# A change to a kernel

A Trainium2 kernel in raw Bass. Each change is traced through the code before it is run; then its result is given, and at the end why.

## The inputs

From the reference program:

~~~python
D_MODEL = 1024
BATCH = 1
SEQ = 256
DEPTH = 2
GDN_HEADS = 4
GDN_DK = 128
GDN_DV = 128
CONV_WIDTH = 4
GDN_CHUNK = 64
ATT_HEADS = 4
ATT_DH = 128
IDX_HEADS = 4
IDX_DH = 64
TOPK_MAX = 256
Q_BLOCK = 128
GLA_HEADS = 4
GLA_DK = D_MODEL // 2 // GLA_HEADS
GLA_DV = D_MODEL // GLA_HEADS
GLA_RANK = 16
GLA_TAU = 16.0
GLA_CHUNK = 64
N_GROUPS = 4
EXPERTS_PER_GROUP = 8
N_EXPERTS = N_GROUPS * EXPERTS_PER_GROUP
TOP_K_EXPERTS = 2
D_EXPERT = 512
MOE_BLOCK = 128
ROPE_THETA = 10000.0
EPS = 1e-6
GDN_QK = GDN_HEADS * GDN_DK
GDN_V = GDN_HEADS * GDN_DV
ATT_W = ATT_HEADS * ATT_DH
EVEN_SPLITS = [GDN_QK, GDN_QK, GDN_V, GDN_V, GDN_HEADS, GDN_HEADS,
               ATT_W, ATT_W, ATT_W, IDX_HEADS * IDX_DH, IDX_DH, IDX_HEADS]
EVEN_IN = int(sum(EVEN_SPLITS))
EVEN_MIX = GDN_V + ATT_W
ODD_SPLITS = [GLA_HEADS * GLA_DK, GLA_HEADS * GLA_DK, GLA_HEADS * GLA_DV,
              GLA_HEADS * GLA_DV, GLA_RANK]
ODD_IN = int(sum(ODD_SPLITS))
ODD_MIX = GLA_HEADS * GLA_DV
def setup_inputs(seed=0):
    out = dict(first_inputs(seed))
    for name, value in second_inputs(seed + 1).items():
        if name != "x":
            out[name + "_2"] = value
    return out
def setup_inputs(seed=0):
    import zlib
    import numpy as np
    out = dict(_drawn_inputs(seed))
    spreads = {}
    factors = {'norm_mix': 3.481,
     'norm_ffn': 2.97,
     'gdn_dt_bias': 8.0,
     'gdn_out_norm': 7.42,
     'gla_b_gate2': 4.635,
     'gla_out_norm': 8.0,
     'router_group_b': 8.0,
     'router_exp_b': 6.865,
     'hawk_norm_2': 6.181,
     'hawk_gate_a_b_2': 8.0,
     'hawk_gate_x_b_2': 8.0,
     'hawk_mem_norm_2': 8.0,
     'nsa_norm_2': 8.0,
     'nsa_pe_k_2': 8.0,
     'nsa_pe_v_2': 12.903,
     'nsa_mem_norm_2': 8.0,
     'final_norm_2': 7.961}
    for name, (base, spread) in spreads.items():
        noise = np.random.default_rng([zlib.crc32(name.encode()), seed]).standard_normal(out[name].shape)
        drawn = base * np.exp(spread * noise) if base else spread * noise
        out[name] = jnp.asarray(drawn.astype(out[name].dtype))
    for name, factor in factors.items():
        out[name] = (out[name] * factor).astype(out[name].dtype)
    return out
~~~

## The kernel

This version passes the check below. Parts that the changes do not touch are left out, as marked.

~~~python
from contextlib import ExitStack
import numpy as np
import concourse.bass as bass
from concourse import mybir
F32 = mybir.dt.float32
I32 = mybir.dt.int32
U32 = mybir.dt.uint32
ALU = mybir.AluOpType
ACT = mybir.ActivationFunctionType
AX = mybir.AxisListType
P = 128
T = 256
TT = T // P
D = 1024
KD = D // P
# ... lines 16 to 25 left out
EXPERTS = 32
GROUPS = 4
PER_GROUP = EXPERTS // GROUPS
# ... lines 29 to 35 stand in the diff
SLOPES_NSA = np.exp2(-8.0 * np.arange(1, 17) / 16).astype(np.float32)
DIL = ((128, 1), (512, 4), (2048, 16))
NSA_H = 16
HD = 64
CMP_BLOCK = 32
# ... lines 41 to 44 left out
C_IDENT = 0
# ... lines 46 to 51 left out
C_IOTA = C_CAUSAL + TT * T
C_INV = C_IOTA + EXPERTS
C_GRP = C_INV + 64 + 32
C_HEAD = C_GRP + EXPERTS
C_ANY = C_HEAD + 8
# ... lines 57 to 63 stand in the diff
def constants():
    a = np.zeros((P, C_END), np.float32)
    r, c = np.arange(P)[:, None], np.arange(P)[None, :]
# ... lines 67 to 73 left out
    d = np.zeros((P, CD_END), np.float32)
    for t in range(TT):
# ... lines 76 to 80 left out
        for n, ok in enumerate(kinds):
            d[:, (n * TT + t) * T:(n * TT + t + 1) * T] = np.where(ok, dist, FAR)
        end = np.arange(NCMP)[None, :] * CMP_STRIDE + CMP_BLOCK - 1
        cd = (i - end).astype(np.float32)
        a[:, C_ANY + t] = (cd >= 0).any(axis=1)
        far = np.where(cd >= 0, cd, FAR).astype(np.float32)
        for h in range(NSA_H):
            at = CD_CMP + ((h % 2) * TT + t) * 128 + (h // 2) * 16
            d[:, at:at + NCMP] = SLOPES_NSA[h] * far
            d[:, at + NCMP] = SLOPES_NSA[h] * np.float32(FAR)
            if t == TT - 1:
                d[:, CD_NSA + h * T:CD_NSA + (h + 1) * T] = SLOPES_NSA[h] * np.where(dist >= 0, dist, FAR).astype(np.float32)
# ... lines 93 to 101 stand in the diff
        a[:, at:at + dim // 2] = 1.0 / (np.float32(ROPE_THETA) ** (np.arange(0, dim, 2, dtype=np.float32) / np.float32(dim)))
    return a, d
class Signal:
    def __init__(self, sem):
        self.sem, self.n, self.start = sem, 0, 0
    def up(self, k=1):
        self.n += k
        return self.sem
    def at(self, k):
        return self.start + k
# ... lines 112 to 138 left out
def program(nc, A, consts, dists, out, last_stage=None):
    with ExitStack() as ctx, ExitStack() as end:
        names = {}
        def sb(stack, name, shape, dt=F32):
            names[name] = names.get(name, 0) + 1
            return stack.enter_context(nc.sbuf_tensor(name if names[name] == 1 else f"{name}_{names[name]}", shape, dt))
        def sem(name):
            return ctx.enter_context(nc.semaphore(name))
# ... lines 147 to 150 left out
        kc = sb(ctx, "kc", [P, C_END])
# ... lines 152 to 157 left out
        bank = [ctx.enter_context(nc.psum_tensor(f"bank{i}", [P, 512], F32)) for i in range(8)]
        expert_out = nc.dram_tensor("expert_out", (EXPERTS * CAP, D), F32, kind="Internal").ap()
        gate_rows = nc.dram_tensor("gate_rows", (2, EXPERTS, T), F32, kind="Internal").ap()
        ident = kc[:, C_IDENT:C_IDENT + P]
        ones = kc[:, C_ONES:C_ONES + P]
        triu = kc[:, C_TRIU:C_TRIU + P]
        def level(n):
            return kc[:, C_LEVEL + n * P:C_LEVEL + (n + 1) * P]
        far_pairs = kc[:, C_FAR:C_FAR + P]
        causal = kc[:, C_CAUSAL:C_CAUSAL + TT * T].rearrange("p (t s) -> p t s", t=TT)
        iota = kc[:, C_IOTA:C_IOTA + EXPERTS]
# ... lines 169 to 174 stand in the diff
            at, rows = where[name]
            return table[:, at + k0:at + (rows if n is None else k0 + n)]
# ... lines 177 to 248 left out
        for half in range(2):
# ... lines 250 to 263 left out
        for half in range(2):
# ... lines 265 to 309 left out
        gates = [memory_kv, sb(st_first, "gates1", [P, 2, D])]
# ... lines 311 to 335 left out
                xn = sb(st, "xn", [P, TT, D])
# ... lines 337 to 487 left out
        def norm_stage(src, gain, shift, dst, load=None, xn=None):
# ... lines 489 to 491 left out
                    xn = sb(st, "xn", [P, TT, D])
# ... lines 493 to 622 left out
        def to_tokens(dst, at=0, n=512, scale=1.0, src_at=0):
            return lambda pair: [(dst[:, t, at:at + n], pair[t][:, src_at:src_at + n], scale) for t in range(TT)]
        def to_channels(dst, m0, scale=1.0):
# ... lines 626 to 648 left out
                        xn = sb(st, "xn", [P, TT, D])
# ... lines 650 to 1126 left out
        def delta_rule(mixed, conv, za, gates, rn):
            U = TT * H
            with ExitStack() as st:
# ... lines 1130 to 1154 left out
                with ExitStack() as st_d:
# ... lines 1156 to 1161 left out
                    products, masked, turned0 = signal("products_ready"), signal("blocks_masked"), signal("tiles_turned")
# ... lines 1163 to 1165 left out
                    zeros_in, start = signal("expert_rows_cleared"), met.n
                    def halves(t):
                        return [t[:, 4 * b:4 * b + 4, :].rearrange("p u i -> p (u i)") for b in range(2)]
                    with Stage(whole, met) as block:
                        @block.gpsimd
                        def _(pool):
# ... lines 1172 to 1179 stand in the diff
                            nc.scalar.activation(decay[:, :, :], decay[:, :, :], ACT.Exp).then_inc(decayed.up(), 1)
                            nc.scalar.activation(egc, gc, ACT.Exp)
                            nc.scalar.activation(kscale, kscale, ACT.Exp)
                            nc.scalar.activation(qg[:, :, :], qg[:, :, :], ACT.Exp)
                            for b in range(2):
                                act.wait_ge(turned0.sem, turned0.at(b + 1))
                                nc.scalar.copy(halves(inv)[b], bank[1 + b][:, :]).then_inc(x_copied.up(), 1)
                            for n in range(1, LEVELS):
                                for b in range(2):
                                    act.wait_ge(x_ready.sem, x_ready.at(2 * (n - 1) + b + 1))
                                    nc.scalar.copy(halves(step)[b], bank[1 + b][:, :]).then_inc(x_copied.up(), 1)
                        @block.vector
                        def _(dve):
                            nc.vector.tensor_copy(wide[:, :, :], g.unsqueeze(2).to_broadcast([P, U, P])).then_inc(g_ready.up(), 1)
# ... lines 1194 to 1206 left out
                            dve.wait_ge(products.sem, products.at(1))
                            for b in range(2):
                                nc.vector.tensor_tensor(halves(lower)[b], bank[3 + b][:, :], halves(decay)[b], ALU.mult).then_inc(vector_steps.up(), 1)
# ... lines 1210 to 1374 left out
        def routing_stage(layer, st, gate_free, routes, parts, gate_halves, mem, plainT):
# ... lines 1376 to 1380 left out
            index = sb(st, "index", [P, TT, 2, 8], U32)
# ... lines 1382 to 1397 left out
            with Stage(whole, met) as block:
# ... lines 1399 to 1465 left out
                def _(dve):
# ... lines 1467 to 1519 left out
                    nc.vector.tensor_reduce(mostf[:, :], bank[5][:, TT * EXPERTS:(TT + 1) * EXPERTS], AX.X, ALU.max)
                    nc.vector.scalar_tensor_tensor(place[:, :, :], iota.unsqueeze(1).to_broadcast([P, TT, EXPERTS]), float(CAP), placed,
# ... lines 1522 to 1529 stand in the diff
                    dve.wait_ge(vector_steps.sem, vector_steps.n)
                    nc.vector.tensor_tensor(spot[:, :], spotf[:, :], empty[:, :], ALU.add)
# ... lines 1532 to 1540 left out
                    nc.vector.tensor_copy(rows[:, :], bank[6][0:EXPERTS, 0:T]).then_inc(rows_ready.up(), 1)
# ... lines 1542 to 1544 left out
        def experts_stage(layer, gates, xn, gain, shift, parts, gate_halves, taken, mem, final_row, final_row_in, next_gain, next_shift):
            c0 = first[f"experts{layer}"]
            PAIRS = EXPERTS // 2
            def layer_signal(name):
                return signal(f"{name}{layer}")
            with ExitStack() as st:
# ... lines 1551 to 1556 left out
                rows = sb(st, "weight_rows", [EXPERTS, T])
                hid_free = layer_signal("hidden_free")
                after_pair = memory_at[layer]
                bounds = sorted(after_pair)
                plainT, lastT = (taken[:, t, :, :].rearrange("p n d -> p (n d)").rearrange("p (k t) -> p k t", t=T) for t in range(TT))
                scaledT = {"hawk": mem[:, :, :].rearrange("p t d -> p (t d)").rearrange("p (k t) -> p k t", t=T), "nsa": lastT} if mem is not None else {}
# ... lines 1563 to 1569 stand in the diff
                gate_in = [layer_signal(f"gate{q}_in_") for q in range(2)]
                silu_done, gated_done = layer_signal("silu_done"), layer_signal("gated_done")
# ... lines 1572 to 1584 stand in the diff
                total_sums, roots, unused = sums[:, 0:2, :], sums[:, 2:4, :], sums[:, 4, 0:1]
                turned_rows = [taken[:, t, 1, :] for t in range(TT)]
                unscaled_rows = [taken[:, t, 0, :] if layer else x[:, t, :] for t in range(TT)]
                x_added, row_scaled, squared = signal("x_added"), signal("keys_scaled"), signal("heads_squared")
# ... lines 1589 to 1603 stand in the diff
                def chunk_of(e, part):
                    return c0 + 3 * e + part + sum(e >= 2 * pair for pair in bounds)
                def spans(first_pair, last_pair):
                    edges = [first_pair, *bounds, last_pair]
                    return list(zip(edges[:-1], edges[1:]))
                def weights(pair, q):
                    return [slot(chunk_of(2 * pair + q, part)) for part in range(3)]
                def weights_in(pe, pair, i, q, part):
                    c = chunk_of(2 * pair + q, part)
                    pe.wait_ge(landed[c % RING].sem, landed_at[c] - 16 * pair + 16 * i)
                for e in range(EXPERTS):
                    for part in range(3):
                        signalled, n = frees_from[part]
                        freed[chunk_of(e, part)] = (signalled.sem, n(e))
# ... lines 1618 to 1621 left out
                values_ready, memory_kept, memory_scaled = signal("memory_values_ready"), signal("memory_kept"), signal("memory_scaled")
                def memory_products(pe, pair, value_bank, key_bank):
# ... lines 1624 to 1628 left out
                    if n:
                        pe.wait_ge(memory_kept.sem, memory_kept.at(2 * n))
# ... lines 1631 to 1681 left out
                def norm_scalar(act):
# ... lines 1683 to 1690 left out
                    nc.scalar.activation(roots[:, 0:1 + layer, :], total_sums[:, 0:1 + layer, :], ACT.Sqrt, scale=1.0 / D).then_inc(root.up(), 1)
# ... lines 1692 to 1699 left out
                with Stage(whole, met) as block:
# ... lines 1701 to 1704 left out
                    def _(pool):
                        pool.wait_ge(met.sem, start)
                        fullest = pool.value_load(most[0:1, 0:1], min_val=0, max_val=T)
                        with pool.If(fullest > CAP):
                            for q in range(2):
                                pool.dma_start(gate_b[:, q, :], gate_rows[layer, q].partition_broadcast(P)).then_inc(gate_in[q].up(16), 16)
                            flat_rows = gate_rows[layer].rearrange("e t -> (e t)")
                            with pool.Fori(0, PAIRS - 1) as i:
                                for q in range(2):
                                    e = 2 * i + q
                                    pool.wait_ge(hid_free.sem, hid_free.start + 2 + FT * (e + 1))
                                    pool.dma_start(gate_b[:, q, :], flat_rows[bass.ds((e + 2) * T, T)].partition_broadcast(P))\
# ... lines 1717 to 1727 stand in the diff
                                for n in range(2):
                                    pool.indirect_dma_start(taken[:, t, n, :], None, expert_out,
                                                            bass.IndirectOffsetOnAxis(ap=row[:, t, n:n + 1], axis=0)).then_inc(taken_in[t].sem, 16)
                    @block.tensor
# ... lines 1732 to 1803 stand in the diff
                            two_experts(0, 0, True)
# ... lines 1805 to 1811 stand in the diff
                            add_late(1)
                        with pe.Else():
                            pe.wait_ge(zeroed.sem, 1)
# ... lines 1815 to 1817 left out
                            def all_tokens(pair, i):
                                for q in range(2):
                                    e = 2 * i + q
                                    w1, w3, w2 = weights(pair, q)
                                    for part in range(2):
                                        weights_in(pe, pair, i, q, part)
                                    for f in range(FT):
                                        pe.wait_ge(hid_free.sem, hid_free.start + FT * e + f + 1)
# ... lines 1826 to 1829 left out
                                        last.then_inc(hid_ready.sem, 1)
                                    weights_in(pe, pair, i, q, 2)
                                    for f in range(FT):
                                        pe.wait_ge(hid_free.sem, hid_free.start + 2 + FT * e + f + 1)
                                        for t in range(TT):
                                            for half in range(2):
                                                last = nc.tensor.matmul(y[t][half][:, :], hid[:, f, t * P:(t + 1) * P],
                                                                        w2[:, f, half * 512:(half + 1) * 512], start=False, stop=False,
                                                                        skip_group_check=True)
# ... lines 1839 to 1848 left out
                            last.then_inc(summed.sem, 1)
                            pe.wait_ge(sum_steps.sem, 2 * TT)
# ... lines 1851 to 1855 left out
                    def _(act):
# ... lines 1857 to 1859 left out
                        with act.If(fullest > CAP):
                            act.wait_ge(signals["gate_rows_stored"].sem, signals["gate_rows_stored"].n)
                            def all_tokens(i):
                                for q in range(2):
                                    for f in range(FT):
                                        u = FT * (2 * i + q) + f
                                        act.wait_ge(hid_ready.sem, hid_ready.start + u + 1)
                                        act.wait_ge(hid_free.sem, hid_free.start + u + 1)
                                        nc.scalar.activation(act_h[:, f % 2, :], bank[f % 2][:, 0:T], ACT.Silu).then_inc(silu_done.sem, 1)
# ... lines 1869 to 1874 left out
                                    all_tokens(i)
# ... lines 1876 to 1895 stand in the diff
                            for a, b in spans(1, PAIRS - 1):
                                if a in after_pair:
# ... lines 1898 to 1908 stand in the diff
                    def _(dve):
                        fullest = dve.value_load(most[0:1, 0:1], min_val=0, max_val=T)
                        with dve.If(fullest > CAP):
                            nc.vector.memset(zero[:, :], 0.0).then_inc(zeroed.sem, 1)
                            with dve.Fori(0, PAIRS) as i:
                                for q in range(2):
                                    dve.wait_ge(gate_in[q].sem, 16 * (i + 1))
                                    for f in range(FT):
                                        u = FT * (2 * i + q) + f
                                        dve.wait_ge(hid_ready.sem, hid_ready.start + u + 1)
                                        nc.vector.tensor_tensor(gated[:, f % 2, :], bank[2 + f % 2][:, 0:T], gate_b[:, q, :], ALU.mult)\
                                            .then_inc(gated_done.sem, 1)
                                        dve.wait_ge(gated_done.sem, u + 1)
                                        dve.wait_ge(silu_done.sem, u + 1)
                                        nc.vector.tensor_tensor(hid[:, f, :], gated[:, f % 2, :], act_h[:, f % 2, :], ALU.mult).then_inc(hid_free.sem, 1)
                            dve.wait_ge(summed.sem, 1)
                            for t in range(TT):
                                for half in range(2):
                                    cols = slice(half * 512, (half + 1) * 512)
                                    nc.vector.tensor_tensor(taken[:, t, 0, cols], y[t][half][:, :], gates[:, 1, cols], ALU.mult).then_inc(sum_steps.up(), 1)
                            dve.wait_ge(sum_steps.sem, sum_steps.n)
                            nc.vector.tensor_tensor(x[:, :, :], x[:, :, :], taken[:, :, 0, :], ALU.add).then_inc(x_added.sem, TT)
                        with dve.Else():
                            def find_members(e, q):
                                shape = [P, TT, CAP]
# ... lines 1934 to 1944 stand in the diff
                            def add_rows(t):
                                dve.wait_ge(taken_in[t].sem, 16 * 2)
                                for n in range(2):
                                    nc.vector.scalar_tensor_tensor(x[:, t, :], taken[:, t, n, :], gains[:, t, n:n + 1], x[:, t, :],
                                                                   ALU.mult, ALU.add).then_inc(merge_steps.up(), 1)
                                    dve.wait_ge(merge_steps.sem, merge_steps.n)
                            def two_experts(i, peeled, closing=False):
                                for q in range(2):
                                    e = 2 * i + q
                                    if closing and q == 0:
                                        dve.wait_ge(member_ready.sem, EXPERTS)
                                        for late_q in range(2):
# ... lines 1957 to 1977 stand in the diff
                            find_members(1, 1)
                            own_tokens(0, 0)
                            dve.wait_ge(gate_ready.sem, 1)
                            two_experts(0, True)
                            with dve.Fori(1, PAIRS - 1) as i:
                                two_experts(i, False)
                            two_experts(PAIRS - 1, False, True)
# ... lines 1985 to 1991 stand in the diff
                        norm_vector(dve)
        def gla_mixer(mixed):
            DV = D // H
# ... lines 1995 to 1998 left out
            sums = gates[0][:, :, :].rearrange("p a (b n) -> p a b n", b=2)
            with ExitStack() as st:
# ... lines 2001 to 2020 left out
                gate_ready, row_in, squared = signal("silu_gate_ready"), signal("gain_row_in"), signal("heads_squared")
# ... lines 2022 to 2025 left out
                def live(a, n, second):
                    s = 1 << n
                    cols = slice(s, 2 * s) if second else slice(0, s)
                    return a[:, :, :].rearrange("p h (m s) -> p (h m) s", s=2 * s)[:, :, cols]
                with Stage(whole, met) as block:
# ... lines 2031 to 2034 left out
                    def _(pe):
                        def channels(j, m0, m1):
# ... lines 2037 to 2039 left out
                            for m in range(m0, m1):
                                rows = min(P, n - m * P)
# ... lines 2042 to 2053 left out
                        def scores(n):
                            pe.wait_ge(scaled.sem, scaled.at(n + 1))
                            qn, kn = qs[n % 2], ks[n % 2]
                            if n < SMALL:
# ... lines 2058 to 2060 left out
                                for u in range(2 * H):
                                    cols = slice((u // H) * P, (u // H + 1) * P)
                                    last = nc.tensor.matmul(bank[b0 + u // H][:, (u % H) * P:(u % H + 1) * P], kn[:, u % H, cols], qn[:, u % H, cols],
                                                            start=True, stop=True)
                            elif n < LEVELS:
# ... lines 2066 to 2068 left out
                                for u in range(2 * H):
                                    for j0 in range(0, P, 2 * s):
                                        rows = max(s, 32)
# ... lines 2072 to 2320 left out
                                    nc.vector.tensor_tensor(stat[:, w % 3, 0:m, 2], stat[:, w % 3, 0:m, 2], units[w]["gates"],
                                                            ALU.mult).then_inc(vector_steps.up(), 1)
# ... lines 2323 to 2479 left out
        def hawk_layer():
            G = len(DIL)
# ... lines 2482 to 2529 left out
        def nsa_layer():
            G = 2
# ... lines 2532 to 2731 left out
                                step(nc.vector.tensor_tensor(w, w, units[u]["gates"], ALU.mult))
# ... lines 2733 to 2803 left out
        def compress(rows, w2k, w2v, cmp_kT, cmp_v):
# ... lines 2805 to 2807 left out
            G, STEPS = 2, CMP_BLOCK // 2
# ... lines 2809 to 2910 left out
~~~

## The check

Each version is built for the chip and then run in the instruction-level simulator with its race detector on. The run must end, and the outputs must be finite and agree with the reference within bounds. A version can fail by a data race, a semaphore race, a deadlock, NaN or inf, wrong values, a read of memory that it has not written, or a refusal by the build. The simulator fills memory that was never written with NaN and refuses most reads of bytes that still belong to an earlier tile.

## Change 1, to the kernel above

~~~diff
--- before.py
+++ after.py
@@ -29,7 +29,8 @@
 FE = 512
 FT = FE // P
 LEVELS = 7
-CAP = 64
+CAP = 32
+NQ = P // CAP
 GLA_TAU = 16.0
 ROPE_THETA = 10000.0
 SLOPES_DIL = np.exp2(-8.0 * np.arange(1, 13) / 12).astype(np.float32)
@@ -57,7 +58,8 @@
 C_SLOT = C_ANY + TT
 C_FAR = C_SLOT + CAP
 C_SPOT = C_FAR + P
-C_END = C_SPOT + 2
+C_FOLD = C_SPOT + 2
+C_END = C_FOLD + CAP
 CD_NSA = 3 * TT * T
 CD_CMP = CD_NSA + 16 * T
 CD_END = CD_CMP + TT * 16 * 16
@@ -93,9 +95,10 @@
     a[:, C_HEAD:C_HEAD + 8] = np.arange(P)[:, None] // 16 == (np.arange(8)[None, :] % 2) * 4 + np.arange(8)[None, :] // 2
     a[:, C_FAR:C_FAR + P] = r // 16 < c // 16
     a[::32, C_PICK] = 1.0
-    a[:, C_SPOT] = 2 * (np.arange(P) % CAP) + np.arange(P) // CAP
+    a[:, C_SPOT] = NQ * (np.arange(P) % CAP) + np.arange(P) // CAP
     a[:, C_SPOT + 1] = np.arange(P) % CAP
     a[:, C_SLOT:C_SLOT + CAP] = 1 + np.arange(CAP)
+    a[:, C_FOLD:C_FOLD + CAP] = r % CAP == np.arange(CAP)[None, :]
     a[:, C_IOTA:C_IOTA + EXPERTS] = np.arange(EXPERTS)
     a[:, C_GRP:C_GRP + EXPERTS] = np.arange(EXPERTS) // PER_GROUP
     for at, dim in ((C_INV, 128), (C_INV + 64, IDX_DH)):
@@ -169,6 +172,7 @@
         group_of = kc[:, C_GRP:C_GRP + EXPERTS]
         pick = kc[:, C_PICK:C_PICK + 1]
         slot_number = kc[:, C_SLOT:C_SLOT + CAP]
+        fold = kc[:, C_FOLD:C_FOLD + CAP]
         head_of = kc[:, C_HEAD:C_HEAD + 8]
         def col(name, k0=0, n=None):
             table, where = (colA, COL_A) if name in COL_A else (colB, COL_B)
@@ -1172,8 +1176,7 @@
                             pool.wait_ge(consts_in.sem, consts_in.n)
                             pool.wait_ge(met.sem, start)
                             zeros = causal[:, 1, 0:P].unsqueeze(1).to_broadcast([P, D // P, P])
-                            for n in range(EXPERTS * CAP // P):
-                                pool.dma_start(expert_out[n * P:(n + 1) * P, :].rearrange("r (c n) -> r c n", n=P), zeros).then_inc(zeros_in.up(16), 16)
+                            pool.dma_start(expert_out[(EXPERTS - 2) * CAP:, :].rearrange("r (c n) -> r c n", n=P), zeros[0:2 * CAP]).then_inc(zeros_in.up(16), 16)
                         @block.scalar
                         def _(act):
                             act.wait_ge(diff.sem, diff.at(1))
@@ -1522,8 +1525,8 @@
                                                    ALU.mult, ALU.add).then_inc(vector_steps.up(), 1)
                     dve.wait_ge(vector_steps.sem, vector_steps.n)
                     nc.vector.tensor_copy(most[:, :], mostf[:, :])
-                    nc.vector.tensor_scalar(spotf[:, :], iota, float(2 * CAP), kc[:, C_SPOT:C_SPOT + 1], ALU.mult, ALU.add)
-                    nc.vector.tensor_scalar(empty[:, :], bank[5][:, TT * EXPERTS:(TT + 1) * EXPERTS], kc[:, C_SPOT + 1:C_SPOT + 2], float(4 * EXPERTS * CAP),
+                    nc.vector.tensor_scalar(spotf[:, :], iota, float(NQ * CAP), kc[:, C_SPOT:C_SPOT + 1], ALU.mult, ALU.add)
+                    nc.vector.tensor_scalar(empty[:, :], bank[5][:, TT * EXPERTS:(TT + 1) * EXPERTS], kc[:, C_SPOT + 1:C_SPOT + 2], float(2 * NQ * EXPERTS * CAP),
                                             ALU.is_le, ALU.mult)
                     nc.vector.tensor_tensor(choice[:, :, 0:2, :], choice[:, :, 0:2, :], place[:, :, :].unsqueeze(2).to_broadcast([P, TT, 2, EXPERTS]),
                                             ALU.mult).then_inc(vector_steps.up(), 1)
@@ -1563,7 +1566,7 @@
                 with ExitStack() as st_r:
                     routing_stage(layer, st_r, hid_free, (gains, slots, row, most, spot, late_w, rows), parts, gate_halves, mem, plainT)
                 hid_ready, y_done = layer_signal("hidden_ready"), layer_signal("expert_out_ready")
-                room = sb(st, "hidden_room", [P, 3840])
+                room = sb(st, "hidden_room", [P, 3072])
                 gate_b, act_h, gated = (room[:, 512 * n:512 * (n + 1)].rearrange("p (q t) -> p q t", q=2) for n in range(3))
                 hid = room[:, 1536:2560].rearrange("p (f t) -> p f t", f=FT)
                 zero = room[:, 2560:3072]
@@ -1572,13 +1575,15 @@
                 zeroed, summed, sum_steps = layer_signal("zero_ready"), layer_signal("experts_summed"), layer_signal("sum_steps")
                 y = [[bank[4 + 2 * t + half] for half in range(2)] for t in range(TT)]
                 member = sb(st, "member", [P, 2, TT, CAP])
-                own_rows = room[:, 0:512]
-                own = room[:, 512:1536].rearrange("p (q c h s) -> p q c h s", q=2, c=KD // 2, h=2)
-                own_silu = room[:, 1536:2048].rearrange("p (q f) -> p q f", q=2)
-                own_hid = room[:, 2048:2304]
-                own_hidT = room[:, 2304:2816].rearrange("p (q f s) -> p q f s", q=2, f=FT)
-                own_y = room[:, 2816:3840].rearrange("p (q n) -> p q n", q=2)
-                gate_h = sb(st, "gate_halves", [P, 512])
+                QC = D // NQ
+                own_rows = room[:, 0:QC]
+                own = room[:, 256:768].rearrange("p (q c h s) -> p q c h s", q=2, c=KD // NQ, h=NQ)
+                own_up = room[:, 768:1280]
+                own_side = room[:, 1280:1792]
+                own_silu = room[:, 1792:1920]
+                own_hidT = room[:, 1920:2176].rearrange("p (q f s) -> p q f s", q=2, f=FT)
+                own_y = room[:, 2176:2688].rearrange("p (q n) -> p q n", q=2)
+                gate_h = sb(st, "gate_quarters", [P, QC])
                 late = sb(st, "late_member", [P, 2, TT, CAP])
                 lateT = sb(st, "late_memberT", [P, 2, T])
                 sums = sb(st, "stat", [P, 5, TT])
@@ -1589,15 +1594,16 @@
                 squares, root, inverse = signal("mean_square_ready"), signal("root_ready"), signal("norm_inverse_ready")
                 normed, tiles_turned = signal("normed"), signal("tiles_turned")
                 late_ready, late_turned, lateT_ready = layer_signal("late_member_ready"), layer_signal("late_member_turned"), layer_signal("late_memberT_ready")
-                gate_ready, late_sum = layer_signal("gate_halves_ready"), layer_signal("late_experts_summed")
-                total = [[bank[0], bank[1]], [bank[7], bank[2]]]
+                gate_ready, late_sum = zeroed, summed
+                total = [[bank[0], bank[1]], [bank[2], bank[3]]]
                 member_ready, sorted_out, rows_copied = layer_signal("member_ready"), layer_signal("tokens_sorted"), layer_signal("own_rows_copied")
                 rows_turned, own_scaled, own_ready = layer_signal("own_rows_turned"), layer_signal("own_tokens_scaled"), layer_signal("own_tokens_ready")
-                own_silu_done, own_hid_done = silu_done, gated_done
-                hid_turned, hidT_ready = layer_signal("own_hidden_turned"), layer_signal("own_hiddenT_ready")
-                y_copied, merge_steps = layer_signal("own_out_copied"), layer_signal("merge_steps")
+                own_silu_done, hidT_ready = silu_done, gated_done
+                up_ready, up_copied, side_copied = layer_signal("own_up_ready"), layer_signal("own_up_copied"), layer_signal("own_side_copied")
+                up_turned, side_turned = layer_signal("own_up_turned"), layer_signal("own_side_turned")
+                y_copied, merge_steps = layer_signal("own_out_copied"), sum_steps
                 taken_in = [layer_signal(f"rows{t}_taken_") for t in range(TT)]
-                y_stored = [layer_signal(f"own_out{q}_stored_") for q in range(2)]
+                y_stored = gate_in
                 start = met.n
                 frees_from = [(hid_ready, lambda e: hid_ready.start + FT * (e + 1)), (hid_ready, lambda e: hid_ready.start + FT * (e + 1)),
                               (y_done, lambda e: y_done.start + e + 1)]
@@ -1717,11 +1723,11 @@
                                         .then_inc(gate_in[q].sem, 16)
                         with pool.Else():
                             pool.wait_ge(signals["expert_rows_cleared"].sem, signals["expert_rows_cleared"].n)
-                            spots = expert_out.rearrange("r (h n) -> (r h) n", h=2)
+                            spots = expert_out.rearrange("r (h n) -> (r h) n", h=NQ)
                             for e in range(EXPERTS - 2):
                                 pool.wait_ge(y_copied.sem, e + 1)
                                 pool.indirect_dma_start(spots, bass.IndirectOffsetOnAxis(ap=spot[:, e:e + 1], axis=0), own_y[:, e % 2, :], None,
-                                                        bounds_check=2 * EXPERTS * CAP - 1, oob_is_err=False).then_inc(y_stored[e % 2].sem, 16)
+                                                        bounds_check=NQ * EXPERTS * CAP - 1, oob_is_err=False).then_inc(y_stored[e % 2].sem, 16)
                             for q in range(2):
                                 pool.wait_ge(y_stored[q].sem, 16 * (PAIRS - 1))
                             for t in range(TT):
@@ -1732,72 +1738,73 @@
                     def _(pe):
                         fullest = pe.value_load(most[0:1, 0:1], min_val=0, max_val=T)
                         with pe.If(fullest <= CAP):
-                            halves = [slice(0, CAP), slice(CAP, 2 * CAP)]
+                            quarters = [slice(h * CAP, (h + 1) * CAP) for h in range(NQ)]
                             def sort_tokens(e, q):
                                 pe.wait_ge(member_ready.sem, e + 1)
                                 for t in range(TT):
-                                    for half in range(2):
-                                        last = nc.tensor.matmul(bank[0][halves[half], :], member[:, q, t, :],
-                                                                xn[:, t, half * 512:(half + 1) * 512], start=(t == 0), stop=(t == TT - 1))
+                                    for h in range(NQ):
+                                        last = nc.tensor.matmul(bank[0][quarters[h], 0:QC], member[:, q, t, :],
+                                                                xn[:, t, h * QC:(h + 1) * QC], start=(t == 0), stop=(t == TT - 1))
                                 last.then_inc(sorted_out.sem, 1)
                             def turn_tokens(e):
                                 pe.wait_ge(rows_copied.sem, e + 1)
-                                for c in range(KD // 2):
+                                for c in range(KD // NQ):
                                     last = nc.tensor.transpose(bank[1][:, c * P:(c + 1) * P], own_rows[:, c * P:(c + 1) * P], ident)
                                 last.then_inc(rows_turned.sem, 1)
+                            def products(dst, q, w):
+                                for k in range(KD):
+                                    last = nc.tensor.matmul(dst[quarters[k % NQ], :], own[:, q, k % 2, k // 2, :], w[:, k, :], start=(k < NQ), stop=(k >= KD - NQ))
+                                return last
+                            def turn_hidden(dst, rows):
+                                for f in range(FT):
+                                    last = nc.tensor.matmul(dst[:, f * CAP:(f + 1) * CAP], rows[:, f::FT], fold, start=True, stop=True)
+                                return last
                             def add_late(q):
                                 pe.wait_ge(lateT_ready.sem, 1)
                                 pe.wait_ge(y_copied.sem, EXPERTS - 1 + q)
-                                for t in range(TT):
-                                    for half in range(2):
-                                        last = nc.tensor.matmul(total[t][half][:, :], lateT[halves[half], q, t * P:(t + 1) * P], own_y[halves[half], q, :],
-                                                                start=(q == 0), stop=(q == 1))
-                                        if q == 1:
-                                            last.then_inc(late_sum.sem, 1)
+                                for h in (0, 2, 1, 3):
+                                    for t in range(TT):
+                                        last = nc.tensor.matmul(total[t][h // 2][:, (h % 2) * QC:(h % 2 + 1) * QC], lateT[quarters[h], q, t * P:(t + 1) * P],
+                                                                own_y[quarters[h], q, :], start=(q == 0), stop=(q == 1))
+                                if q == 1:
+                                    last.then_inc(late_sum.sem, 1)
                             def two_experts(pair, i, peeled, closing=False):
                                 for q in range(2):
                                     e = 2 * i + q
                                     w1, w3, w2 = weights(pair, q)
                                     pe.wait_ge(own_ready.sem, e + 1)
-                                    for part, w in enumerate((w1, w3)):
-                                        weights_in(pe, pair, i, q, part)
-                                        for k in range(KD):
-                                            for half in range(2):
-                                                cols = slice(half * FE // 2, (half + 1) * FE // 2)
-                                                last = nc.tensor.matmul(bank[2 + q][halves[half], part * FE // 2:(part + 1) * FE // 2],
-                                                                        own[:, q, k % 4, k // 4, :], w[:, k, cols],
-                                                                        start=(k == 0), stop=(k == KD - 1))
-                                    last.then_inc(hid_ready.sem, FT)
+                                    weights_in(pe, pair, i, q, 0)
+                                    products(bank[2], q, w1).then_inc(up_ready.sem, 1)
                                     if not closing or q == 0:
                                         sort_tokens(e + 1, 1 - q)
+                                    weights_in(pe, pair, i, q, 1)
+                                    products(bank[3], q, w3).then_inc(hid_ready.sem, FT)
+                                    pe.wait_ge(up_copied.sem, e + 1)
+                                    turn_hidden(bank[4], own_up).then_inc(up_turned.sem, 1)
+                                    if not closing or q == 0:
+                                        turn_tokens(e + 1)
+                                    pe.wait_ge(side_copied.sem, e + 1)
+                                    if closing and q == 1:
+                                        pe.wait_ge(lateT_ready.sem, 1)
+                                    turn_hidden(bank[7], own_side).then_inc(side_turned.sem, 1)
+                                    if closing and q == 1:
+                                        add_late(0)
+                                    weights_in(pe, pair, i, q, 2)
+                                    pe.wait_ge(hidT_ready.sem, e + 1)
                                     if closing and q == 0:
                                         pe.wait_ge(late_ready.sem, 1)
-                                        if bounds:
-                                            pe.wait_ge(memory_kept.sem, memory_kept.at(2 * len(bounds)))
                                         for late_q in range(2):
                                             for t in range(TT):
-                                                for half in range(2):
+                                                for h in range(NQ):
                                                     cols = slice(late_q * T + t * P, late_q * T + (t + 1) * P)
-                                                    last = nc.tensor.matmul(bank[7][halves[half], cols], late[:, late_q, t, :], ident, start=True, stop=True)
+                                                    last = nc.tensor.matmul(bank[7][quarters[h], cols], late[:, late_q, t, :], ident, start=True, stop=True)
                                         last.then_inc(late_turned.sem, 1)
-                                    pe.wait_ge(own_hid_done.sem, e + 1)
-                                    if closing and q == 1:
-                                        add_late(0)
-                                    for f in range(FT):
-                                        for half in range(2):
-                                            last = nc.tensor.matmul(bank[4][halves[half], f * CAP:(f + 1) * CAP], own_hid[:, f::FT],
-                                                                    ident[:, halves[half]], start=True, stop=True)
-                                    last.then_inc(hid_turned.sem, 1)
-                                    if not closing or q == 0:
-                                        turn_tokens(e + 1)
-                                    weights_in(pe, pair, i, q, 2)
-                                    pe.wait_ge(hidT_ready.sem, e + 1)
                                     if not peeled:
                                         pe.wait_ge(y_copied.sem, e - 1)
                                     for f in range(FT):
-                                        for half in range(2):
-                                            last = nc.tensor.matmul(bank[5 + q][halves[half], :], own_hidT[:, q, f, :],
-                                                                    w2[:, f, half * 512:(half + 1) * 512], start=(f == 0), stop=(f == FT - 1))
+                                        for h in range(NQ):
+                                            last = nc.tensor.matmul(bank[5 + q][quarters[h], 0:QC], own_hidT[:, q, f, :],
+                                                                    w2[:, f, h * QC:(h + 1) * QC], start=(f == 0), stop=(f == FT - 1))
                                     last.then_inc(y_done.sem, 1)
                             sort_tokens(0, 0)
                             turn_tokens(0)
@@ -1805,7 +1812,7 @@
                             for a, b in spans(1, PAIRS - 1):
                                 if a in after_pair:
                                     memory_products(pe, a, bank[0], bank[7])
-                                    pe.wait_ge(memory_kept.sem, memory_kept.at(2 * bounds.index(a) + 1))
+                                    pe.wait_ge(memory_kept.sem, memory_kept.at(2 * bounds.index(a) + 2))
                                 with pe.Fori(a, b) as i:
                                     two_experts(a, i, False)
                             two_experts(PAIRS - 1, PAIRS - 1, False, True)
@@ -1876,20 +1883,24 @@
                         with act.Else():
                             def copy_rows(e):
                                 act.wait_ge(sorted_out.sem, e + 1)
-                                nc.scalar.copy(own_rows[:, :], bank[0][:, :]).then_inc(rows_copied.sem, 1)
-                            def hidden(e, q):
-                                act.wait_ge(hid_ready.sem, FT * (e + 1))
-                                nc.scalar.activation(own_silu[:, q, :], bank[2 + q][:, 0:FE // 2], ACT.Silu).then_inc(own_silu_done.sem, 1)
+                                nc.scalar.copy(own_rows[:, :], bank[0][:, 0:QC]).then_inc(rows_copied.sem, 1)
+                            def copy_up(e):
+                                act.wait_ge(up_ready.sem, e + 1)
+                                nc.scalar.copy(own_up[:, :], bank[2][:, :]).then_inc(up_copied.sem, 1)
+                            def silu_up(e):
+                                act.wait_ge(up_turned.sem, e + 1)
+                                nc.scalar.activation(own_silu[:, :], bank[4][:, 0:P], ACT.Silu).then_inc(own_silu_done.sem, 1)
                             copy_rows(0)
-                            for half in range(2):
-                                rows = slice(half * CAP, (half + 1) * CAP)
-                                ins = nc.scalar.copy(gate_h[rows, :], gates[rows, 1, half * 512:(half + 1) * 512])
+                            for h in range(NQ):
+                                rows = slice(h * CAP, (h + 1) * CAP)
+                                ins = nc.scalar.copy(gate_h[rows, :], gates[rows, 1, h * QC:(h + 1) * QC])
                             ins.then_inc(gate_ready.sem, 1)
                             def two_experts(i):
                                 for q in range(2):
                                     e = 2 * i + q
-                                    hidden(e, q)
+                                    copy_up(e)
                                     copy_rows(e + 1)
+                                    silu_up(e)
                             two_experts(0)
                             for name in after_pair.values():
                                 scale_memory(act, name)
@@ -1898,11 +1909,13 @@
                                     keep_memory(act, a, bank[0], bank[7])
                                 with act.Fori(a, b) as i:
                                     two_experts(i)
-                            hidden(EXPERTS - 2, 0)
+                            copy_up(EXPERTS - 2)
                             copy_rows(EXPERTS - 1)
+                            silu_up(EXPERTS - 2)
                             act.wait_ge(late_turned.sem, 1)
                             nc.scalar.copy(lateT[:, :, :].rearrange("p q t -> p (q t)"), bank[7][:, :]).then_inc(lateT_ready.sem, 1)
-                            hidden(EXPERTS - 1, 1)
+                            copy_up(EXPERTS - 1)
+                            silu_up(EXPERTS - 1)
                         nc.scalar.activation(unused, ones[:, 0:1], ACT.Sqrt)
                         norm_scalar(act)
                     @block.vector
@@ -1934,11 +1947,11 @@
                                 nc.vector.tensor_tensor(member[:, q], slots[:, :, bass.ds(e, 1)].to_broadcast(shape),
                                                         slot_number.unsqueeze(1).to_broadcast(shape), ALU.is_equal).then_inc(member_ready.sem, 1)
                             def own_tokens(e, q):
-                                tiles = [P, KD // 2, 2, CAP]
+                                tiles = [P, KD // NQ, NQ, CAP]
                                 def tile_columns(a):
-                                    return a.rearrange("p (h c) -> p c h", h=2).unsqueeze(3).to_broadcast(tiles)
+                                    return a.rearrange("p (h c) -> p c h", h=NQ).unsqueeze(3).to_broadcast(tiles)
                                 dve.wait_ge(rows_turned.sem, e + 1)
-                                nc.vector.tensor_tensor(own[:, q], bank[1][:, :].rearrange("p (c h s) -> p c h s", c=KD // 2, h=2),
+                                nc.vector.tensor_tensor(own[:, q], bank[1][:, 0:QC].rearrange("p (c h s) -> p c h s", c=KD // NQ, h=NQ),
                                                         tile_columns(gain), ALU.mult).then_inc(own_scaled.sem, 1)
                                 dve.wait_ge(own_scaled.sem, e + 1)
                                 nc.vector.tensor_tensor(own[:, q], own[:, q], tile_columns(shift), ALU.add).then_inc(own_ready.sem, 1)
@@ -1957,21 +1970,21 @@
                                             ins = nc.vector.tensor_tensor(late[:, late_q], member[:, late_q], late_w[:, :, late_q:late_q + 1].to_broadcast([P, TT, CAP]),
                                                                           ALU.mult)
                                         ins.then_inc(late_ready.sem, 1)
+                                    dve.wait_ge(hid_ready.sem, FT * (e + 1))
+                                    nc.vector.tensor_copy(own_side[:, :], bank[3][:, :]).then_inc(side_copied.sem, 1)
                                     dve.wait_ge(own_silu_done.sem, e + 1)
-                                    nc.vector.tensor_tensor(own_hid[:, :], bank[2 + q][:, FE // 2:], own_silu[:, q, :],
-                                                            ALU.mult).then_inc(own_hid_done.sem, 1)
-                                    dve.wait_ge(hid_turned.sem, e + 1)
-                                    nc.vector.tensor_copy(own_hidT[:, q].rearrange("p f s -> p (f s)"),
-                                                          bank[4][:, 0:FE // 2]).then_inc(hidT_ready.sem, 1)
-                                    if closing and q == 1:
-                                        for t in range(TT):
-                                            add_rows(t)
-                                    else:
+                                    dve.wait_ge(side_turned.sem, e + 1)
+                                    nc.vector.tensor_tensor(own_hidT[:, q].rearrange("p f s -> p (f s)"), bank[7][:, 0:P], own_silu[:, :],
+                                                            ALU.mult).then_inc(hidT_ready.sem, 1)
+                                    if not closing or q == 0:
                                         own_tokens(e + 1, 1 - q)
                                     dve.wait_ge(y_done.sem, e + 1)
                                     if not peeled:
                                         dve.wait_ge(y_stored[q].sem, 16 * i)
-                                    nc.vector.tensor_tensor(own_y[:, q, :], bank[5 + q][:, :], gate_h[:, :], ALU.mult).then_inc(y_copied.sem, 1)
+                                    nc.vector.tensor_tensor(own_y[:, q, :], bank[5 + q][:, 0:QC], gate_h[:, :], ALU.mult).then_inc(y_copied.sem, 1)
+                                    if closing and q == 1:
+                                        for t in range(TT):
+                                            add_rows(t)
                                     if not closing:
                                         find_members(e + 2, q)
                             find_members(0, 0)
@@ -1985,7 +1998,7 @@
                             for t in range(TT):
                                 for half in range(2):
                                     xs = x[:, t, half * 512:(half + 1) * 512]
-                                    dve.wait_ge(late_sum.sem, 2 * t + half + 1)
+                                    dve.wait_ge(late_sum.sem, 1)
                                     ins = nc.vector.tensor_tensor(xs, xs, total[t][half][:, :], ALU.add)
                                 ins.then_inc(x_added.sem, 1)
                         x_added.n += TT
~~~

### Trace

1. Hunks in order.
- `CAP` 64→32, new `NQ` = 4.
- `C_FOLD` adds 32 columns to `kc`; `C_SPOT` becomes `NQ*(p % CAP) + p // CAP`; `fold` is a [128, 32] view.
- Clearing of `expert_out`: one DMA over the last 2*CAP rows.
- Routing: `spotf`, `empty` scaled by `NQ`.
- `room` 3840→3072 columns, views re-cut; `gate_h` [P, 256].
- Signals aliased: `gate_ready, late_sum = zeroed, summed`; `hidT_ready = gated_done`; `merge_steps = sum_steps`; `y_stored = gate_in`. `total` is banks 0, 1, 2, 3.
- Pool: scatter with h=4.
- PE: quarters, `products` into banks 2 and 3, `turn_hidden` into banks 4 and 7, `add_late` re-cut.
- Scalar: `copy_up`, `silu_up`. Vector: `own_side` copy, product from bank 7, `add_rows` moved after the `own_y` write, late wait 1.

2. Constants and `fold`. `a[:, C_FOLD:C_FOLD + CAP] = r % CAP == np.arange(CAP)[None, :]` broadcasts [128,1] against [1,32]: legal. `turn_hidden` takes `rows[:, f::FT]` (128 × 128) against `fold` (128 × 32), giving 128 × 32 in `dst`, each value the sum of the four quarter partials. `C_FOLD` is written before `kc` loads. Closed.

3. Clearing. Rows 960 to 1023 are 64 rows, and `zeros[0:2*CAP]` has 64 partitions, so the shapes agree. Are uncleared rows read? The loop `for e in range(EXPERTS - 2)` scatters experts 0 to 29; a gathered row belongs to a real token slot, so it is either scattered or in experts 30 and 31, which are cleared. A spot for expert e, slot s, quarter h is 128e + 4s + h, which indexes the (r h) view of 4 × 1024 rows. Empty slots gain 2·4·32·32 = 8192, above the bound 4095. Closed.

4. `room`. The largest fast-path end is `own_y` at 2688; the fallback's `zero` ends at 3072. The views `own_rows` 0:256, `own` 256:768, `own_up` 768:1280, `own_side` 1280:1792, `own_silu` 1792:1920, `own_hidT` 1920:2176 do not overlap. `own` is 2·2·4·32 = 512 columns. Closed.

5. Products. For k = 0..7, quarter k % 4 starts at k < 4 and stops at k ≥ 4, so quarter 1 gets k = 1 and 5. `own` has h = k // 2, c = k % 2, which matches `"p (h c) -> p c h"`. Does the start in quarter 1 clear quarter 0's bits? The Trainium skill's PSUM page puts the zero region at one bank × the written quadrants, and each quarter is one quadrant of 32. Closed by that.

6. Pipeline for e = 0, e = 15, e = 30.
- e = 0: `products(bank[2])` → `up_ready` 1 → `copy_up(0)` → `up_copied` 1 → bank 4 → `up_turned` 1 → `silu_up(0)`. Bank 3 → `hid_ready` 4 → `own_side` → bank 7 → `side_turned` 1 → product, `hidT_ready` 1 → `y_done` 1.
- e = 15: rewriting bank 2 follows the wait `up_copied` 15 made at e = 14; bank 3 follows `side_copied` 15; banks 4 and 7 follow `hidT_ready` 15, which the vector raised after `own_silu_done` 15. `turn_tokens(16)` writes bank 1 after `own_ready` 16, awaited at the top of the trip.
- At a memory step banks 0 and 7 are taken over: bank 7's reader was awaited by `hidT_ready`, and `memory_kept.at(2 * bounds.index(a) + 2)` holds the next writes.
- e = 30, closing: the transposes into bank 7 follow `hidT_ready` 31, and at e = 31 `lateT_ready` 1 precedes `turn_hidden(bank[7], own_side)`.
These close. No cyclic wait appears among them.

7. `add_late(0)` writes banks 0 to 3. Their last readers are `copy_rows(31)`, awaited in `turn_tokens(31)`; the vector's bank 1 read, awaited by `own_ready` 32; `up_copied` 32; and `side_copied` 32. Order closes. What of the written-bits? For q = 0, h = 0 writes `total[t][0]` columns 0:256 with start and no stop; h = 1 later writes columns 256:512 of the same bank, again with start. The PSUM page says the second first-matmul clears the bits of the whole bank on the quadrants written, here all four. At q = 1, h = 0 comes with start=False onto columns 0:256 with clear bits, so it overwrites expert 30's share. Columns 0:256 and 512:768 of expert 30's contribution are lost. Tokens routed to expert 30 get wrong values if that output is ever delivered. A real fault; how a check treats the open group is not shown.

8. Aliased signals. `zeroed` and `summed` are used only as `.sem` with absolute targets, one branch each. `y_stored` waits for `16 * i` and `16 * (PAIRS - 1)`, absolute, and the branches exclude each other. `gated_done` waits are absolute as well. `sum_steps` differs: is its Python count fresh in the Else branch?

9. In the vector's `If(fullest > CAP)` body, traced first, `.then_inc(sum_steps.up(), 1)` stands in a 2 × 2 loop. `up` does `self.n += k`, so `n` goes 0 → 4 at build time, whichever branch the chip takes. The Else body then traces `add_rows(0)`: n = 0 of the loop does `.then_inc(merge_steps.up(), 1)`, now the same object, so `n` = 5, followed by `dve.wait_ge(merge_steps.sem, merge_steps.n)`, a wait for 5.

10. At run time on the fast path the If body is skipped, so the semaphore is 0. The first `scalar_tensor_tensor` raises it to 1, and the vector then waits for 5. The other `sum_steps` increments printed are in the skipped body; the remaining three of `add_rows` stand behind this very wait in the same in-order vector queue. With a separate `merge_steps` the targets were 1, 2, 3, 4. With the alias they are 5, 6, 7, 8. The wait is never met.

11. Does the run reach it? `add_rows` stands in `if closing and q == 1`, reached whenever `fullest <= 32` in a layer. Mean load is 256·2/32 = 16 tokens per expert; the actual counts are not shown. A layer above 32 takes the fallback, where `sum_steps` reaches 4 against a wait of 4 and nothing hangs. Either of the two expert layers at or below 32 is enough to hang.

12. Ranking. The aliased count blocks the vector engine at its first `add_rows` on every schedule of the fast path; the lost half of expert 30 (step 7) lies in the same branch, but its values reach `x` only after `add_rows`, so the hang is met first. The forecast is a deadlock at the wait for 5 on `sum_steps`, with escape only if both layers overflow 32 tokens.

Verdict before the run: it deadlocks (chance of passing: 6 in 100).

### Result

The version failed with a data race.

~~~text
PsumBankConflict: PSUM bank conflict (core 0): PE WRITE(bank0) and the earlier PE WRITE(bank0) both use PSUM bank 0, partitions 0-31, and nothing orders them: the earlier instruction is PE instruction #2382 and engine PE is only synchronized with PE instructions through #2373. PSUM collision: two Tensor Engine matmuls from different row tiles (stationary operands at SBUF partitions 0 and 32, tiling mode 32x128) write the same PSUM bank quadrant (partitions 0-127 and 0-127) without ordering. The PE array runs different row tiles of one tiling mode concurrently; on trn2 this is NRT error 1004 (PSUM_COLLISION) at 4 or more fp32 columns per matmul and silently wrong sums at 1-2 columns.
Prior Instruction I-2824 :  PE Matmult wait:S[own_out_copied0]>=31 out=[dt.float32@bank0_set:[[512, 128], [1, 256]]] in=[dt.float32@hidden_room_set+2176:[[3072, 32], [1, 256]], dt.float32@late_memberT_set:[[512, 32], [1, 128]]] start_tensor_calc=True stop_tensor_calc=False tile_size=(32, 128) tile_position=(0, 0) 
Current Instruction I-2828 :  PE Matmult out=[dt.float32@bank0_set+256:[[512, 128], [1, 256]]] in=[dt.float32@hidden_room_set+100480:[[3072, 32], [1, 256]], dt.float32@late_memberT_set+16384:[[512, 32], [1, 128]]] start_tensor_calc=True stop_tensor_calc=False tile_size=(32, 128) tile_position=(32, 0) 
~~~

## Trying a fix

The message names two PE writes to bank 0. I-2824 waits for own_out_copied0 >= 31, so it is `add_late(0)` with h = 0, t = 0; it writes columns 0:256 with operands at partition 0. I-2828, four matmuls later in the order (0, 2, 1, 3), is h = 1, t = 0; it writes columns 256:512 with operands at partition 32. The change's `total[t][h // 2]` gives two row tiles one bank, and queue order does not separate them. Banks 1 to 3 repeat this. One repair is one bank per row tile: bank h, with t choosing the columns, and the vector's reads re-cut alike. One start per bank must serve both t, which also cures the lost sums of step 7. `merge_steps` needs its own count, as steps 9 and 10 show.

~~~diff
--- before.py
+++ after.py
@@ -1596,5 +1596,5 @@
                 late_ready, late_turned, lateT_ready = layer_signal("late_member_ready"), layer_signal("late_member_turned"), layer_signal("late_memberT_ready")
                 gate_ready, late_sum = zeroed, summed
-                total = [[bank[0], bank[1]], [bank[2], bank[3]]]
+                total = [bank[h] for h in range(NQ)]
                 member_ready, sorted_out, rows_copied = layer_signal("member_ready"), layer_signal("tokens_sorted"), layer_signal("own_rows_copied")
                 rows_turned, own_scaled, own_ready = layer_signal("own_rows_turned"), layer_signal("own_tokens_scaled"), layer_signal("own_tokens_ready")
@@ -1602,5 +1602,5 @@
                 up_ready, up_copied, side_copied = layer_signal("own_up_ready"), layer_signal("own_up_copied"), layer_signal("own_side_copied")
                 up_turned, side_turned = layer_signal("own_up_turned"), layer_signal("own_side_turned")
-                y_copied, merge_steps = layer_signal("own_out_copied"), sum_steps
+                y_copied, merge_steps = layer_signal("own_out_copied"), layer_signal("merge_steps")
                 taken_in = [layer_signal(f"rows{t}_taken_") for t in range(TT)]
                 y_stored = gate_in
@@ -1763,8 +1763,9 @@
                                 pe.wait_ge(lateT_ready.sem, 1)
                                 pe.wait_ge(y_copied.sem, EXPERTS - 1 + q)
-                                for h in (0, 2, 1, 3):
+                                for h in range(NQ):
                                     for t in range(TT):
-                                        last = nc.tensor.matmul(total[t][h // 2][:, (h % 2) * QC:(h % 2 + 1) * QC], lateT[quarters[h], q, t * P:(t + 1) * P],
-                                                                own_y[quarters[h], q, :], start=(q == 0), stop=(q == 1))
+                                        last = nc.tensor.matmul(total[h][:, t * QC:(t + 1) * QC], lateT[quarters[h], q, t * P:(t + 1) * P],
+                                                                own_y[quarters[h], q, :], start=(q == 0 and t == 0), stop=(q == 1),
+                                                                skip_group_check=True)
                                 if q == 1:
                                     last.then_inc(late_sum.sem, 1)
@@ -1997,8 +1998,8 @@
                             two_experts(PAIRS - 1, False, True)
                             for t in range(TT):
-                                for half in range(2):
-                                    xs = x[:, t, half * 512:(half + 1) * 512]
+                                for h in range(NQ):
+                                    xs = x[:, t, h * QC:(h + 1) * QC]
                                     dve.wait_ge(late_sum.sem, 1)
-                                    ins = nc.vector.tensor_tensor(xs, xs, total[t][half][:, :], ALU.add)
+                                    ins = nc.vector.tensor_tensor(xs, xs, total[h][:, t * QC:(t + 1) * QC], ALU.add)
                                 ins.then_inc(x_added.sem, 1)
                         x_added.n += TT
~~~

Each bank 0 to 3 now takes writes from one row tile only, and its former readers are already awaited. The start at q = 0, t = 0 clears the bank's bits; t = 1 overwrites and q = 1 adds, under the kernel's own `skip_group_check` form. The new semaphore still leaves fewer than before the change. The remaining risks are the single `late_sum` increment over four row tiles and a fault that this early stop hid. Chance of passing: 79 in 100.

The patched version passed the check.

The run shows the patched version passing: the write conflict is gone, though the version was not run on a chip. The patch cures the fault without any new ordering, since the repeated `late_sum` waits ask for the same count of 1; bank h belongs to row tile h, and the quarters, the reduced `CAP` and the other aliased signals stay. It gives up the alias of `merge_steps`, and the vector's last adds into `x` become eight of 256 columns instead of four of 512. The start flags and the separate count were not run alone, so neither is proven by itself.

## Why change 1 failed

The deciding rule is on the Trainium skill's PSUM page: different row tiles may not access one PSUM bank at the same time, and software must order them. Disjoint columns do not help. Before the change, `total[t][half]` gave every bank the rows of one half only, so a bank had a single row tile.

A chip is exposed: the page measured error 1004 at 4 or more columns, and here there are 256. Whether this pair overlaps in time was not run.

The trace in hindsight. Step 7 went wrong. It found h = 0 and h = 1 in one bank and wrote "Order closes" after checking only the earlier readers of banks 0 to 3. Whether the writes themselves may run together was never asked. `lateT[quarters[h], q, ...]` starts at partitions 0, 32, 64 and 96, so each h is a row tile.

Step 12 ranked the hang first. The PE reaches `add_late(0)` once `y_copied` is 31, while `add_rows` stands after the vector's last `own_y` write, the 32nd, so the conflict comes earlier on the fast path.

Step 7's lost sums follow from the written-bit rule it cites, and steps 9 and 10 from `up` counting at build time. The patched version removes both, but neither fault was run alone.

To carry over. When a change slices a matmul's contraction rows into row tiles, of 32 or of 64 partitions, list for each PSUM bank which stationary start partitions write it. Two different ones of one tiling mode in one bank and quadrant need ordering or separate banks, even on disjoint columns.
